# A change to a kernel

A Trainium2 kernel in Tile. Each change is traced through the code before it is run; then its result is given, and at the end why.

## The inputs

From the reference program:

~~~python
D_MODEL = 2048
BATCH = 1
SEQ = 128
DEPTH = 1
DEC_BATCH = 1
DEC_SEQ = 512
PAST_LEN = 128
GRID_W = 64
N_HEADS = 8
QK_NOPE_DIM = 128
ROPE_DIM = 64
V_DIM = 128
KV_RANK = 256
ATTN_W = N_HEADS * V_DIM
CONV_W = D_MODEL - ATTN_W
CONV_K = 3
Q_COLS = N_HEADS * (QK_NOPE_DIM + ROPE_DIM)
IN_COLS = Q_COLS + KV_RANK + ROPE_DIM + 3 * CONV_W
D_FF = -(-8 * D_MODEL // (3 * 256)) * 256
Q_BLOCK = 128
ROPE_THETA = 10000.0
EPS = 1e-6
kernel_name = "hybrid_mla_shortconv_diffusion_step"
_drawn_inputs = setup_inputs
def setup_inputs(seed: int = 0) -> dict:
    key = jax.random.key(seed)
    ks = jax.random.split(key, 24)
    f32 = jnp.float32
    def nrm(k, shape, s=1.0):
        return jax.random.normal(k, shape, f32) * s
    def gain(k, shape):
        return 1.0 + 0.05 * jax.random.normal(k, shape, f32)
    return {
        'x_prompt': nrm(ks[0], (BATCH, SEQ, D_MODEL)),
        'x_sample': nrm(ks[1], (DEC_BATCH, DEC_SEQ, D_MODEL)),
        'cache_ckv': nrm(ks[2], (DEC_BATCH, DEPTH, PAST_LEN, KV_RANK)),
        'cache_krope': nrm(ks[3], (DEC_BATCH, DEPTH, PAST_LEN, ROPE_DIM)),
        'c': nrm(ks[4], (DEC_BATCH, D_MODEL)),
        'c_ctx': nrm(ks[5], (D_MODEL,)),
        'w_ada': nrm(ks[6], (DEPTH, D_MODEL, 6 * D_MODEL), 0.5 * D_MODEL ** -0.5),
        'b_ada': nrm(ks[7], (DEPTH, 6 * D_MODEL), 0.02),
        'g_norm1': gain(ks[8], (DEPTH, D_MODEL)),
        'w_in': nrm(ks[9], (DEPTH, D_MODEL, IN_COLS), D_MODEL ** -0.5),
        'g_kv': gain(ks[10], (DEPTH, KV_RANK)),
        'w_uk': nrm(ks[11], (DEPTH, KV_RANK, N_HEADS, QK_NOPE_DIM), KV_RANK ** -0.5),
        'w_uv': nrm(ks[12], (DEPTH, KV_RANK, N_HEADS, V_DIM), KV_RANK ** -0.5),
        'w_conv': nrm(ks[13], (DEPTH, CONV_K, CONV_W), CONV_K ** -0.5),
        'g_attn_out': gain(ks[14], (DEPTH, ATTN_W)),
        'g_conv_out': gain(ks[15], (DEPTH, CONV_W)),
        'w_out': nrm(ks[16], (DEPTH, D_MODEL, D_MODEL), D_MODEL ** -0.5),
        'g_norm2': gain(ks[17], (DEPTH, D_MODEL)),
        'w_gate_up': nrm(ks[18], (DEPTH, D_MODEL, 2 * D_FF), D_MODEL ** -0.5),
        'w_down': nrm(ks[19], (DEPTH, D_FF, D_MODEL), D_FF ** -0.5),
        'g_final': gain(ks[20], (D_MODEL,)),
    }
def setup_inputs(seed=0):
    import zlib
    import numpy as np
    out = dict(_drawn_inputs(seed))
    spreads = {}
    factors = {'cache_krope': 3.351, 'g_attn_out': 5.654, 'g_conv_out': 5.62, 'g_norm2': 4.099}
    for name, (base, spread) in spreads.items():
        noise = np.random.default_rng([zlib.crc32(name.encode()), seed]).standard_normal(out[name].shape)
        drawn = base * np.exp(spread * noise) if base else spread * noise
        out[name] = __import__('jax').numpy.asarray(drawn.astype(out[name].dtype))
    for name, factor in factors.items():
        out[name] = (out[name] * factor).astype(out[name].dtype)
    return out
~~~

## The kernel

This version passes the check below. Parts that the changes do not touch are left out, as marked.

~~~python
from contextlib import ExitStack
import numpy as np
import concourse.bacc as bacc
import concourse.bass as bass
import concourse.tile as tile
from concourse import mybir
from concourse.bass_utils import run_bass_kernel_spmd
F32 = mybir.dt.float32
F32R = mybir.dt.float32r
AF = mybir.ActivationFunctionType
ALU = mybir.AluOpType
AX = mybir.AxisListType
P = 128
D = 2048
KT = D // P
NH = 8
NOPE = 128
ROPE = 64
KVR = 256
CW = 1024
DFF = 5632
NMID = DFF // P
CHUNK = 4
NU = KT // 4
ND_U = (NMID - CHUNK) // 4
WINDOW = KT // 2
S = 512
C = 128
QK = NOPE + ROPE
SCALE = QK ** -0.5
EPS = 1e-6
GRID_W = 64
NR, NT, ND = 57, 3, 6
NEARLY = 8
GROUPS = [(0,), (1,)] + [(k, k + 1) for k in range(2, KT, 2)]
RATES = (1.3, 0.0, 1.3, 0.0, 0.2)
PRODUCTS = (("p1", 0, "b11", 322), ("p2", 1, "b21", 322), ("p6", 5, "t2", 322), ("p7", 3, "t3", 322),
            ("p4", 2, "t4", 322), ("p5", 4, "n1", 320), ("p3", 6, "b22", 320))
LAG = 1
_OFF = {}
def _columns(*names):
    n = 0
    for name, w in names:
        _OFF[name] = (n, n + w)
        n += w
    return n
NFIRST = _columns(("bada1", 2 * 32), ("g1", 2 * KT), ("gkv", 2), ("ctx", 2 * P), ("ctxkr", P), ("sel", 4))
NCONST = _columns(("bada2", 2 * 64), ("g2", 2 * KT), ("gattn", 8), ("gconv", 8), ("gfin", KT), ("wconv", 24), ("ident", P))
def build(nc, a):
    with tile.TileContext(nc, schedule_with_timeline_sim=True) as tc, ExitStack() as es:
        pool = es.enter_context(tc.tile_pool(name="sb", bufs=1))
        dram = es.enter_context(tc.tile_pool(name="dr", bufs=1, space=bass.MemoryType.DRAM))
        _emit(nc, tc, pool, dram, a)
def _emit(nc, tc, pool, dram, a):
    V, A, T, G = nc.vector, nc.scalar, nc.tensor, nc.gpsimd
    psums = ExitStack()
    psum = psums.enter_context(tc.tile_pool(name="ps", bufs=1, space=bass.MemoryType.PSUM, reuse_waits="tile"))
    def R(dtype=F32, shape=(P, 2, 320), name="r"):
        return pool.tile(list(shape), dtype, name=name, tag="R", bufs=NR)
    def T1(dtype=F32, shape=(P, 2, 320), name="t1"):
        return pool.tile(list(shape), dtype, name=name, tag="T1", bufs=NT)
    def T2(dtype=F32, shape=(P, 2, 320), name="t2"):
        return pool.tile(list(shape), dtype, name=name, tag="T2", bufs=NT)
    def brief(n, name):
        return pool.tile([P, n], F32, name=name, tag="D", bufs=ND)
    def dr(name, shape):
        return dram.tile(list(shape), F32, name=name, tag=name, bufs=1)
    def tagged(tag, shape, bufs, dtype=F32):
        return pool.tile(list(shape), dtype, name=tag, tag=tag, bufs=bufs)
    def small(shape, name, bufs=2):
        return tagged(name, shape, bufs)
    def psA():
        return psum.tile([P, 2, 512], F32, name="psA", tag="psA", bufs=2)
    def psB():
        return psum.tile([P, 512], F32, name="psB", tag="psB", bufs=4)
    def sam(t):
        return t[:, :, 0:256]
    def pro(t):
        return t[:, :, 256:320]
    def row(t):
        return t[:, :, 0:320]
    def two(ap, n):
        return ap.rearrange("p (j n) -> p j n", j=2)
    PARTS = ((0, sam), (1, pro))
    def last_of(engine):
        return next(i for i in reversed(nc.cur_bb.bb.instructions) if i.engine == engine.engine)
    class after:
        def __init__(self, *ins):
            self.c = [tc.issue_after(i) for i in ins]
        def __enter__(self):
            for c in self.c:
                c.__enter__()
        def __exit__(self, *e):
            for c in self.c:
                c.__exit__(*e)
    def split(hi, lo, src):
        A.copy(hi, src)
        return V.tensor_tensor(lo, src, hi.bitcast(F32), op=ALU.subtract)
    def split_mul(hi, lo, src, s):
        A.mul(hi, src, s)
        V.scalar_tensor_tensor(lo, src, s, hi.bitcast(F32), op0=ALU.mult, op1=ALU.subtract)
    def load(src, shape):
        raw = tagged("wr", shape, 2)
        nc.sync.dma_start(raw, src)
        return raw
    def wsplit(raw):
        hi, lo = tagged("wh", raw.shape, 2, F32R), tagged("wl", raw.shape, 2, F32R)
        newest[V] = split(hi, lo, raw).ins
        background(2)
        return hi, lo
    def mm3(out, w, x, first, last, n=320, halves=(0, 1)):
        for i, (p, q) in enumerate(((0, 0), (0, 1), (1, 0))):
            for j in halves:
                newest[T] = T.matmul(out[:, j, 0:n], w[p], x[q][:, j, 0:n], start=first and i == 0, stop=last and i == 2).ins
    def fetch(dst, src):
        with after(newest[nc.sync]):
            newest[nc.sync] = nc.sync.dma_start(dst, src).ins
    newest = {}
    cc = pool.tile([P, KT, 2], F32, name="cc")
    newest[nc.sync] = nc.sync.dma_start(cc, a["cc"]).ins
    const = pool.tile([P, NCONST], F32, name="const")
    const1 = R(F32, (P, NFIRST))
    def cst(name, *dims):
        lo, hi = _OFF[name]
        ap = (const1 if name in ("bada1", "g1", "gkv", "ctx", "ctxkr", "sel") else const)[:, lo:hi]
        if len(dims) == 2:
            ap = ap.rearrange("p (a b) -> p a b", a=dims[0])
        return ap
    ident = cst("ident")
    bada = cst("bada2", 64, 2)
    ones = pool.tile([P, P], F32, name="ones")
    G.memset(ones, 1.0)
    eps = pool.tile([P, 1], F32, name="eps")
    G.memset(eps, EPS)
    sc = pool.tile([P, KT, 2], F32, name="sc")
    scp = R(F32, (P, KT, 32))
    G.memset(scp, 0.0)
    A.activation(sc, cc, AF.Silu)
    A.copy(scp[:, :, 0:2], sc)
    mod1 = pool.tile([P, KT, 2, 2], F32, name="mod1")
    mod2 = pool.tile([P, 64, 2], F32, name="mod2")
    def rstd(ssq, width, halves=(0, 1), out=None, wide=False):
        out = out or R()
        v, t = T2(), T1()
        pa = psA() if wide else None
        ps = {j: pa[:, j, 0:320] if wide else psB()[:, 0:320] for j in halves}
        for j in halves:
            T.matmul(ps[j], ones, ssq[:, j, :], start=True, stop=True)
        for j in halves:
            A.activation(t[:, j, :], ps[j], AF.Ln, bias=eps, scale=1.0 / width)
            V.tensor_scalar(v[:, j, :], ps[j], 1.0 / width, EPS, op0=ALU.mult, op1=ALU.add)
        hs = slice(halves[0], halves[-1] + 1)
        vv, tt, oo = v[:, hs, :], t[:, hs, :], out[:, hs, :]
        A.activation(oo, tt, AF.Exp, scale=-0.5)
        V.tensor_tensor(tt, oo, oo, op=ALU.mult)
        V.scalar_tensor_tensor(tt, tt, -0.5, vv, op0=ALU.mult, op1=ALU.mult)
        V.scalar_tensor_tensor(oo, tt, 1.5, oo, op0=ALU.add, op1=ALU.mult)
        return out
    def add_sq(acc, t, first, e=G):
        if first:
            A.activation(acc, t, AF.Square)
        else:
            q = T2()
            qv = q if len(t.shape) == 3 else q[:, 0, :]
            A.activation(qv, t, AF.Square)
            e.tensor_tensor(acc, acc, qv, op=ALU.add)
    def ada1(g):
        pb = psB()
        for q in range(4):
            if q % 2:
                ws = [R(F32, (P, 2, 256)) for _ in range(2)]
                for i in range(2):
                    fetch(ws[i], a["ada1"][g, q, :, 2 * i:2 * i + 2])
            else:
                w = tagged("wr", (P, 4, 256), 2)
                fetch(w, a["ada1"][g, q])
                ws = [w[:, 0:2], w[:, 2:4]]
            for i in range(2):
                for j in range(4):
                    T.matmul(pb[32 * j:32 * j + 32, 0:P], scp[:, 4 * q + 2 * i + j // 2, :],
                             ws[i][:, j // 2, (j % 2) * P:(j % 2 + 1) * P], start=q + i == 0, stop=q + i == 4)
        if g == 0:
            fetch(const1, a["const1"])
        ev = small([P, 256], "ev", 1)
        A.copy(ev[:, 0:P], pb[:, 0:P])
        T.matmul(pb[:, 256:260], ev[:, 0:P], cst("sel"), start=True, stop=True)
        b = cst("bada1").rearrange("p (s k v) -> p k s v", s=2, v=2)[:, g]
        V.tensor_tensor(mod1[:, g], two(pb[:, 256:260], 2), b, op=ALU.add)
        V.scalar_tensor_tensor(mod1[:, g, 1], mod1[:, g, 1], 1.0, cst("g1", KT, 2)[:, g, :], op0=ALU.add, op1=ALU.mult)
    def ada2(b):
        acc = [brief(512, "acc") for _ in range(2)]
        for q in range(8):
            ws = [brief(512, "aw") for _ in range(2)]
            for kk in range(2):
                nc.sync.dma_start(ws[kk], a["ada2"][b, q, :, kk])
            for kk in range(2):
                k = 2 * q + kk
                with after(newest[V]):
                    for v in range(2):
                        if k == 0:
                            V.tensor_scalar(acc[v], ws[kk], sc[:, k, v:v + 1], None, op0=ALU.mult)
                        else:
                            V.scalar_tensor_tensor(acc[v], ws[kk], sc[:, k, v:v + 1], acc[v],
                                                   op0=ALU.mult, op1=ALU.add)
                yield
        yield
        yield
        with after(newest[T]):
            pb = psB()
            for v in range(2):
                for j in range(4):
                    T.matmul(pb[32 * j:32 * j + 32, v * P:(v + 1) * P], ones[:, 0:32], acc[v][:, j * P:(j + 1) * P],
                             start=True, stop=True)
            ev = small([P, 256], "ev", 1)
            A.copy(ev, pb[:, 0:256])
        yield
        with after(newest[T]):
            for v in range(2):
                T.transpose(pb[:, 256 + v * P:256 + (v + 1) * P], ev[:, v * P:(v + 1) * P], ident)
            col = pb[:, 256:512].rearrange("p (v j x) -> p j v x", v=2, j=4)[:, :, :, 0]
            fs = slice(4 * b, 4 * b + 4)
            V.tensor_tensor(mod2[:, fs, :], col, bada[:, 4 * b:4 * b + 4, :], op=ALU.add)
            if 8 <= b < 12:
                g = cst("g2", KT, 2)[:, 4 * (b - 8):4 * (b - 8) + 4, :]
                V.scalar_tensor_tensor(mod2[:, fs, :], mod2[:, fs, :], 1.0, g, op0=ALU.add, op1=ALU.mult)
    def ada2_steps():
        prev = iter(())
        for b in (0, 1, 2, 3, 4, 8, 5, 9, 6, 10, 7, 11, 12, 13, 14, 15):
            gen = ada2(b)
            for _ in range(16):
                next(gen)
                next(prev, None)
                yield b
            prev = gen
        for _ in prev:
            yield b
    steps = ada2_steps()
    credit = [0.0, 0.0]
    def background(n):
        credit[0] += n * credit[1]
        while credit[0] >= 1:
            credit[0] -= 1
            next(steps, None)
    def rest_of_background():
        for _ in steps:
            pass
    def modulate(xk, sh, sc_):
        hi, lo = R(F32R, (P, 2, 322)), R(F32R, (P, 2, 322))
        for v, f in PARTS:
            split_mul(f(hi), f(lo), f(xk), sc_[:, v:v + 1])
        split(hi[:, :, 320:322], lo[:, :, 320:322], sh.unsqueeze(2).broadcast_to([P, 2, 2]))
        return hi, lo
    def scaled(ps, r, out=None):
        t, c2 = out or T1(), small([P, 2], "c2", 3)
        V.tensor_tensor(t, row(ps), r, op=ALU.mult)
        V.tensor_copy(c2, ps[:, :, 320])
        return t, c2
    def finish(ps, r, out=None):
        t, c2 = scaled(ps, r)
        o = R() if out is None else None
        for v, f in PARTS:
            A.activation(f(o) if out is None else out[v], f(t), AF.Identity, bias=c2[:, v:v + 1])
        return o
    hs = []
    part = [None] * NEARLY
    ssq = R()
    for k in GROUPS[0]:
        ada1(k)
    for gi, ks in enumerate(GROUPS):
        ws = {}
        for k in ks:
            x = T1()
            fetch(x, a["x"][k])
            raw = [R(F32, (P, 4, P)) for _ in range(2)]
            for i in range(2):
                fetch(raw[i], a["w_early"][k][:, 4 * i:4 * i + 4])
            hs.append(modulate(x, mod1[:, k, 0], mod1[:, k, 1]))
            add_sq(ssq, x, k == 0)
            ws[k] = [tagged(n, (P, NEARLY, P), 2, F32R) for n in ("wh", "wl")]
            for i in range(2):
                newest[V] = split(*(t[:, 4 * i:4 * i + 4, :] for t in ws[k]), raw[i]).ins
        if gi + 1 < len(GROUPS):
            for k in GROUPS[gi + 1]:
                ada1(k)
        for m in range(NEARLY):
            ps = psA()
            for k in ks:
                mm3(ps, [t[:, m, :] for t in ws[k]], hs[k], k == ks[0], k == ks[-1], 322)
            if gi == 0:
                part[m] = R(F32, (P, 2, 322))
                V.tensor_copy(part[m], ps[:, :, 0:322])
            else:
                V.tensor_tensor(part[m], ps[:, :, 0:322], part[m], op=ALU.add)
    r1 = rstd(ssq, D)
    nc.sync.dma_start(const, a["const"])
    cos, sin = R(F32, (P, 2, 256)), R(F32, (P, 2, 256))
    nc.sync.dma_start(cos, a["rope"][0])
    nc.sync.dma_start(sin, a["rope"][1])
    def rope(p):
        o, t = R(), T2(F32, (P, 2, 256))
        V.tensor_tensor(sam(o), sam(p), cos, op=ALU.mult)
        for q in range(4):
            i, o_ = 32 * q, 32 * (q ^ 1)
            V.tensor_tensor(t[o_:o_ + 32], sam(p)[i:i + 32], sin[i:i + 32], op=ALU.mult)
        V.tensor_tensor(sam(o), sam(o), t, op=ALU.add)
        A.copy(pro(o), pro(p))
        return o
    ckv_h, ckv_l = [R(F32R, (P, 640)) for _ in range(2)], [R(F32R, (P, 640)) for _ in range(2)]
# ... lines 309 to 313 left out
    def early_ckv():
        ps = [finish(part[i], r1) for i in range(2)]
        q = R()
        add_sq(q, ps[0], True)
        add_sq(q, ps[1], False, V)
        rk = rstd(q, KVR)
        ctx = cst("ctx", 2, P)
        for i in range(2):
            n = T1()
            V.scalar_tensor_tensor(n, ps[i], cst("gkv")[:, i:i + 1], rk, op0=ALU.mult, op1=ALU.mult)
            split(ckv_h[i][:, 0:128], ckv_l[i][:, 0:128], ctx[:, i, :])
            split(two(ckv_h[i][:, 128:640], 256), two(ckv_l[i][:, 128:640], 256), sam(n))
            A.copy(two(ckvp[:, i, :], 64), pro(n))
        nc.scalar.dma_start(a["o_ckv"], ckvp)
    def early_kr():
        ko = rope(finish(part[2], r1))
        split(kr_h[:, 0:128], kr_l[:, 0:128], cst("ctxkr"))
        split(two(kr_h[:, 128:640], 256), two(kr_l[:, 128:640], 256), sam(ko))
        for i in range(2):
            G.memset(krp[i], 0.0)
            A.copy(two(krp[i][64 * i:64 * i + 64, :], 64), pro(ko)[64 * i:64 * i + 64])
        nc.scalar.dma_start(a["o_kr"], krp[0][0:64, :])
    def early_qr():
        qr.append(rope(finish(part[3 + len(qr)], r1)))
    def early_qn():
        qn.append(finish(part[7], r1))
    early = [early_ckv, early_kr, early_qr, early_qr, early_qr, early_qr, early_qn]
    def proj(w, xs, pieces=(0, 1), n=320):
        ps = psA()
        lo, hi = 8 * pieces[0], 8 * pieces[-1] + 8
        raw = load(w[:, lo:hi], (P, hi - lo, P))
        for k in range(hi - lo):
            if k % 8 == 0:
                ws = wsplit(raw[:, k:k + 8, :])
            mm3(ps, [t[:, k % 8, :] for t in ws], xs[k], k == 0, k == hi - lo - 1, n)
        return ps
    def seq(t):
        return two(t[:, 0:S], 256), two(t[:, S:640], 64)
    credit[1] = RATES[0]
    wcv = cst("wconv", 8, 3)
    conv = [dr(f"conv{c}", (P, 640)) for c in range(8)]
    cssq = R()
    for c in range(8):
        z, y = T2(F32, (P, 640)), T2(F32, (P, 640))
        finish(proj(a["w_rest"][3 * c], hs, n=322), r1, seq(z))
        t, c2 = scaled(proj(a["w_rest"][3 * c + 1], hs, n=322), r1)
        for v, f in PARTS:
            V.scalar_tensor_tensor(seq(z)[v], f(t), c2[:, v:v + 1], seq(z)[v], op0=ALU.add, op1=ALU.mult)
        A.mul(y, z, wcv[:, c, 1:2])
        for lo, hi in ((0, S), (S, 640)):
            V.scalar_tensor_tensor(y[:, lo + 1:hi], z[:, lo:hi - 1], wcv[:, c, 0:1], y[:, lo + 1:hi],
                                   op0=ALU.mult, op1=ALU.add)
            V.scalar_tensor_tensor(y[:, lo:hi - 1], z[:, lo + 1:hi], wcv[:, c, 2:3], y[:, lo:hi - 1],
                                   op0=ALU.mult, op1=ALU.add)
        t, c2 = scaled(proj(a["w_rest"][3 * c + 2], hs, n=322), r1, R())
        for v, f in PARTS:
            V.scalar_tensor_tensor(f(t), f(t), c2[:, v:v + 1], seq(y)[v], op0=ALU.add, op1=ALU.mult)
        nc.scalar.dma_start(two(conv[c], 320), t)
        if early:
            early.pop(0)()
# ... lines 374 to 378 left out
    def kv_pair(pr):
        raw = load(a["w_kv"][pr], (P, 2, 2, 256))
        both = wsplit(raw)
        uk, uv = [t[:, 0] for t in both], [t[:, 1] for t in both]
        pk = R(F32, (P, 5, C))
        def keys(e):
            cs = slice(e * P, (e + 1) * P)
            ps = psA()
            for r in range(2):
                mm3(ps, [t[:, r, cs] for t in uk], (two(ckv_h[r], 320), two(ckv_l[r], 320)), r == 0, r == 1)
            kh, kl = R(F32R), R(F32R)
            split(kh, kl, row(ps))
# ... lines 391 to 418 left out
    def q_split(h):
        pr, e = h // 2, h % 2
        qh, ql, qs = R(F32R, (P, S)), R(F32R, (P, S)), R(F32R, (P, S))
        split_mul(two(qh, 256), two(ql, 256), sam(qn[h]), SCALE)
        a0, b0 = 64 * e, 64 * (1 - e)
        split_mul(two(qs[a0:a0 + 64, :], 256), two(qs[b0:b0 + 64, :], 256), sam(qr[pr])[a0:a0 + 64], SCALE)
        qp = small([P, C], "qnp")
        A.mul(two(qp, 64), pro(qn[h]), SCALE)
        return qh, ql, qs, qp
    anchor = []
    def softmax(s, p):
        nm, sm = small([P, 1], "nm", 3), small([P, 1], "sm", 3)
        i = V.tensor_reduce(nm, s, axis=AX.XY if len(s.shape) == 3 else AX.X, op=ALU.max, negate=True)
        anchor[:] = [A.activation(p, s, AF.Exp, bias=nm, accum_out=sm).ins, i.ins]
        V.reciprocal(sm, sm)
        V.tensor_scalar(p, p, sm, None, op0=ALU.mult)
# ... lines 435 to 484 left out
    def gain(t, g):
        hl = R(F32R), R(F32R)
        split_mul(*hl, t, g)
        return hl
# ... lines 489 to 511 left out
    def add_gated(ps, r, m):
        t = T1()
        V.tensor_tensor(t, row(ps), r, op=ALU.mult)
        for v, f in PARTS:
            V.scalar_tensor_tensor(f(x1[m]), f(t), mod2[:, m, v:v + 1], f(x1[m]), op0=ALU.mult, op1=ALU.add)
# ... lines 517 to 519 left out
    with after(*late):
# ... lines 521 to 525 left out
        for m in range(KT):
# ... lines 527 to 533 left out
            if m == 12:
                with after(newest[T]):
                    ra = rstd(assq, CW, out=assq)
    del nv
    def splits(xs, n, wide):
        (b1, b2), e = xs, G if wide else V
        ta, tb = T1(F32, (P, 2, n)), T2(F32, (P, 2, n))
        e.tensor_tensor(ta[:, 0], b1[:, 1], b2[:, 1], op=ALU.subtract)
        e.tensor_tensor(ta[:, 1], b1[:, 1], b1[:, 0], op=ALU.subtract)
        e.tensor_tensor(tb[:, 0], b2[:, 1], ta[:, 1], op=ALU.subtract)
        e.tensor_tensor(tb[:, 1], b2[:, 0], tb[:, 0], op=ALU.subtract)
        out = {}
        one = R(F32R, (P, 2, n))
        split(one[:, 0], one[:, 1], b1[:, 0])
        out["b11"] = one[:, 0], one[:, 1]
        for t, names in ((b2, ("b21", "b22")), (ta, ("t3", "n1")), (tb, ("t2", "t4"))):
            hi, lo = R(F32R, (P, 2, n)), R(F32R, (P, 2, n))
            split(hi, lo, t)
            for k, name in enumerate(names):
                out[name] = hi[:, k], lo[:, k]
        return out
    ssq = R()
# ... lines 556 to 558 left out
    for m in range(KT):
        add_gated(proj(a["w_out"][m], na, (1,)), ra, m)
        add_sq(ssq, x1[m], m == 0, G if m < KT - 2 else V)
        u = (T1 if m % 2 else T2)(F32, (P, 2, 322))
        for v, f in PARTS:
            A.mul(f(u), f(x1[m]), mod2[:, 32 + m, v:v + 1])
        G.tensor_copy(u[:, 0, 320:322], mod2[:, 16 + m, :])
        G.memset(u[:, 1, 320:322], 0.0)
        nc.scalar.dma_start(two(x1d[m], 320), x1[m])
        us.append(u)
        if m % 2:
            hs.append(splits(us, 322, False))
            us = []
    del na, x1
    r2 = rstd(ssq, D, wide=True)
    psums.close()
    psum = psums.enter_context(tc.tile_pool(name="ps8", bufs=1, space=bass.MemoryType.PSUM, reuse_waits="tile"))
    def psB():
        return psum.tile([P, 512], F32, name="bank", tag="bank", bufs=8)
    def weights(src):
        q = tagged("wr", (P, 2, 8, P), 2)
        nc.sync.dma_start(q[:, :, 0:4, :], src)
        V.tensor_tensor(q[:, :, 4:6, :], q[:, :, 1:4:2, :], q[:, :, 0:1, :].broadcast_to([P, 2, 2, P]), op=ALU.add)
        V.tensor_tensor(q[:, :, 6, :], q[:, :, 5, :], q[:, :, 1, :], op=ALU.add)
        V.tensor_tensor(q[:, :, 7, :], q[:, :, 6, :], q[:, :, 2, :], op=ALU.add)
        hi, lo = tagged("wh", (P, 2, 7, P), 2, F32R), tagged("wl", (P, 2, 7, P), 2, F32R)
        newest[V] = split(hi, lo, q[:, :, 1:8, :]).ins
        background(2)
        return hi, lo
    def seven(units):
        ps = {}
        for u, (src, xs) in enumerate(units):
            w = weights(src)
            for name, i, x, n in PRODUCTS:
                if u == 0:
                    ps[name] = psB()
                n = min(n, xs[0][x][0].shape[-1])
                for kp in range(2):
                    for t, (p, q) in enumerate(((0, 0), (0, 1), (1, 0))):
                        newest[T] = T.matmul(ps[name][:, 0:n], w[p][:, kp, i, :], xs[kp][x][q][:, 0:n],
                                             start=u + kp + t == 0, stop=u == len(units) - 1 and kp + t == 3).ins
        return ps
    mid = [dr(f"mid{i}", (P, 640)) for i in range(NMID)]
    credit[1] = RATES[4]
    for i in range(NMID):
        ps = seven([(a["w_gu"][i, u], hs[2 * u:2 * u + 2]) for u in range(NU)])
        e0, e1 = T1(F32, (P, 2, 322)), T2(F32, (P, 2, 322))
        g, up = T1(F32, (P, 2, 322)), T2(F32, (P, 2, 322))
        t, u2, u3, u4 = e0[:, 0], e0[:, 1], e1[:, 0], e1[:, 1, 0:320]
        A.copy(t, ps["p1"][:, 0:322])
        V.tensor_tensor(g[:, 0], ps["p2"][:, 0:322], t, op=ALU.add)
        V.tensor_tensor(u2, t, ps["p6"][:, 0:322], op=ALU.subtract)
        V.tensor_tensor(u3, u2, ps["p7"][:, 0:322], op=ALU.subtract)
        V.tensor_tensor(up[:, 0], ps["p4"][:, 0:322], u3, op=ALU.subtract)
        V.tensor_tensor(u4, u2[:, 0:320], ps["p5"][:, 0:320], op=ALU.subtract)
        V.tensor_tensor(up[:, 1, 0:320], ps["p5"][:, 0:320], u3[:, 0:320], op=ALU.subtract)
        V.tensor_tensor(g[:, 1, 0:320], ps["p3"][:, 0:320], u4, op=ALU.add)
        G.tensor_tensor(row(g), row(g), r2, op=ALU.mult)
        G.tensor_tensor(row(up), row(up), r2, op=ALU.mult)
        for v, f in PARTS:
            A.activation(f(g), f(g), AF.Silu, bias=g[:, 0, 320 + v:321 + v])
            V.scalar_tensor_tensor(f(up), f(up), up[:, 0, 320 + v:321 + v], f(g), op0=ALU.add, op1=ALU.mult)
        nc.scalar.dma_start(two(mid[i], 320), row(up))
    del hs, r2
    rest_of_background()
    y = [[dr(f"y{mp}_{i}", (P, 640)) for i in range(2)] for mp in range(KT // 2)]
    there = {}
    visits = 2 * (ND_U - 1) + WINDOW
    for n in range(visits):
        mp = n % (KT // 2)
        first = n < KT // 2
        if n % 2 == 0 and n // 2 < ND_U:
            xs = []
            for k in range(2):
                bs = T1(), T2()
                for e in range(2):
                    nc.sync.dma_start(bs[e], two(mid[4 * (n // 2) + 2 * k + e], 320))
                xs.append(splits(bs, 320, True))
            there[n // 2] = xs
        units = [u for u in there if 2 * u <= n < 2 * u + WINDOW]
        ps = seven([(a["w_down"][u, n - 2 * u], there[u]) for u in units])
        for u in units:
            if n == 2 * u + WINDOW - 1:
                del there[u]
        ps = {k: p[:, 0:320] for k, p in ps.items()}
        ya, yb = T1(), T2()
        t, u2, u3, u4 = (brief(320, x) for x in ("e0", "e1", "e2", "e3"))
        A.copy(t, ps["p1"])
        V.tensor_tensor(u2, t, ps["p6"], op=ALU.subtract)
        if first:
            V.tensor_tensor(ya[:, 0], ps["p2"], t, op=ALU.add)
        else:
            for i, yt in enumerate((ya, yb)):
                nc.sync.dma_start(yt, two(y[mp][i], 320))
            G.tensor_tensor(ya[:, 0], ya[:, 0], t, op=ALU.add)
            V.tensor_tensor(ya[:, 0], ps["p2"], ya[:, 0], op=ALU.add)
        V.tensor_tensor(u3, u2, ps["p7"], op=ALU.subtract)
        if first:
            V.tensor_tensor(yb[:, 0], ps["p4"], u3, op=ALU.subtract)
            V.tensor_tensor(yb[:, 1], ps["p5"], u3, op=ALU.subtract)
            V.tensor_tensor(u4, u2, ps["p5"], op=ALU.subtract)
            V.tensor_tensor(ya[:, 1], ps["p3"], u4, op=ALU.add)
        else:
            G.tensor_tensor(yb, yb, u3.unsqueeze(1).broadcast_to([P, 2, 320]), op=ALU.subtract)
            V.tensor_tensor(u4, u2, ps["p5"], op=ALU.subtract)
            V.tensor_tensor(yb[:, 0], ps["p4"], yb[:, 0], op=ALU.add)
            V.tensor_tensor(yb[:, 1], ps["p5"], yb[:, 1], op=ALU.add)
            G.tensor_tensor(ya[:, 1], ya[:, 1], u4, op=ALU.add)
            V.tensor_tensor(ya[:, 1], ps["p3"], ya[:, 1], op=ALU.add)
        for i, yt in enumerate((ya, yb)):
            nc.scalar.dma_start(two(y[mp][i], 320), yt)
    x1 = [None] * KT
    for n in range(visits - KT // 2, visits):
        for i in range(2):
            m = 2 * (n % (KT // 2)) + i
            x1[m], t = R(), (T1 if i else T2)()
            nc.sync.dma_start(x1[m], two(x1d[m], 320))
            nc.sync.dma_start(t, two(y[m // 2][i], 320))
            for v, f in PARTS:
                V.scalar_tensor_tensor(f(x1[m]), f(t), mod2[:, 48 + m, v:v + 1], f(x1[m]), op0=ALU.mult, op1=ALU.add)
    mids = []
    for i in range(CHUNK):
        t = (T1 if i % 2 else T2)()
        nc.sync.dma_start(t, two(mid[NMID - CHUNK + i], 320))
        mids.append((R(F32R), R(F32R)))
        split(*mids[i], t)
    ws = []
    for mp in range(8):
        raw = tagged("wr", (P, 2, CHUNK, P), 2)
        nc.sync.dma_start(raw, a["w_tail"][mp])
        for e in range(2):
            ws.append((R(F32R, (P, CHUNK, P)), R(F32R, (P, CHUNK, P))))
            split(*ws[-1], raw[:, e])
    def rstd_tokens(ssq, n):
        ps, c = psB(), n // P
        v, t, y = (small([P, 3], s)[:, 0:c] for s in ("rv", "rt", "ry"))
        col = ps[:, n:n + c]
        for i in range(c):
            T.matmul(col[:, i:i + 1], ssq[:, i * P:(i + 1) * P], ones[:, 0:1], start=True, stop=True)
        A.activation(t, col, AF.Sqrt, bias=eps, scale=1.0 / D)
        V.tensor_scalar(v, col, 1.0 / D, EPS, op0=ALU.mult, op1=ALU.add)
        V.reciprocal(y, t)
        V.tensor_tensor(t, y, y, op=ALU.mult)
        V.scalar_tensor_tensor(t, t, -0.5, v, op0=ALU.mult, op1=ALU.mult)
        V.scalar_tensor_tensor(y, t, 1.5, y, op0=ALU.add, op1=ALU.mult)
        for i in range(c):
            T.matmul(ps[:, i * P:(i + 1) * P], y[:, i:i + 1].broadcast_to([P, P]), ident, start=True, stop=True)
        return ps[:, 0:n]
    def out_y(ms, cs, n, off, rf):
        o = brief(len(ms) * n, "o").rearrange("p (m n) -> p m n", m=len(ms))
        for i, m in enumerate(ms):
            V.scalar_tensor_tensor(two(o[:, i], n // 2), x1[m][:, :, cs], cst("gfin")[:, m:m + 1], two(rf, n // 2),
                                   op0=ALU.mult, op1=ALU.mult)
        nc.sync.dma_start(a["o_y"][:, ms[0]:ms[-1] + 1, off:off + n], o)
    rf = None
    for c0, c1, off in ((128, 320, 0), (0, 128, 384)):
        n = 2 * (c1 - c0)
        fssq = brief(n, "fssq")
        for m in range(KT):
            pb = psB()
            for kk in range(CHUNK):
                for i, (p, q) in enumerate(((0, 0), (0, 1), (1, 0))):
                    T.matmul(two(pb[:, 0:n], n // 2), ws[m][p][:, kk, :], mids[kk][q][:, :, c0:c1],
                             start=kk + i == 0, stop=kk == CHUNK - 1 and i == 2)
            newest[T] = last_of(T)
            for v, lo, hi in ((0, c0, min(c1, 256)), (1, 256, c1)):
                if lo < hi:
                    xo = x1[m][:, :, lo:hi]
                    V.scalar_tensor_tensor(xo, two(pb[:, 0:n], n // 2)[:, :, lo - c0:hi - c0], mod2[:, 48 + m, v:v + 1], xo,
                                           op0=ALU.mult, op1=ALU.add)
            sq = two(fssq if m == 0 else T2(F32, (P, n)), n // 2)
            A.activation(sq, x1[m][:, :, c0:c1], AF.Square)
            newest[V] = last_of(V)
            if m:
                e = V if m > KT - 3 else G
                e.tensor_tensor(two(fssq, n // 2), two(fssq, n // 2), sq, op=ALU.add)
            if off and m == 2:
                with after(newest[T]):
                    rf = rstd_tokens(last, 384)
            if off and 4 <= m < KT - 2:
                with after(newest[V]):
                    for i in range((m - 4) * KT // 10, (m - 3) * KT // 10):
                        out_y([i], slice(128, 320), 384, 0, rf)
        last = fssq
    rf = rstd_tokens(last, 256)
    for ms in ([0], [1], [2, 3], [4, 5], [6, 7], [8, 9], [10, 11], [12, 13], [14], [15]):
        out_y(ms, slice(0, 128), 256, 384, rf)
    psums.close()
def _cols(w, m):
    return np.ascontiguousarray(w.reshape(KT, P, m, P).transpose(2, 1, 0, 3))
def _blocks(w):
    return np.stack([w[..., 0, 1, :], w[..., 0, 0, :], w[..., 1, 0, :], w[..., 1, 1, :]], axis=-2)
def _feat(v):
    return v.reshape(-1, P).T
def _select():
    s = np.zeros((P, 4), np.float32)
    for j in range(4):
        for v in range(2):
            s[32 * j + v, 2 * (j % 2) + v] = 1.0
    return s
def _tables():
    rows = S // GRID_W
    row = np.repeat(np.arange(rows, dtype=np.float32), GRID_W)
    col = np.tile(np.arange(GRID_W, dtype=np.float32), rows)
    nf = ROPE // 4
    inv = np.float32(10000.0) ** (-np.arange(nf, dtype=np.float32) / np.float32(nf))
    ang = np.concatenate([row[:, None] * inv, col[:, None] * inv], axis=-1).astype(np.float32)
    cos, sin = np.cos(ang).T, np.sin(ang).T
    return np.ascontiguousarray(np.stack([np.concatenate([cos] * 4), np.concatenate([sin, -sin] * 2)])
                                .reshape(2, P, 2, 256).astype(np.float32))
def _arrays(i):
    i = {k: np.asarray(v) for k, v in i.items()}
    d = {}
    xs, xp = i["x_sample"][0], i["x_prompt"][0]
    x = np.concatenate([xs[:256], xp[:64], xs[256:], xp[64:]])
    d["x"] = np.ascontiguousarray(x.T.reshape(KT, P, 2, 320))
    dup = lambda v: np.repeat(_feat(v)[:, :, None], 2, axis=2).reshape(P, -1)
    ctxT = i["cache_ckv"][0, 0].T
    krT = i["cache_krope"][0, 0].T
# ... lines 778 to 787 left out
        np.eye(P, dtype=np.float32),
# ... lines 789 to 818 left out
_OUTS = {"o_y": (P, KT, S + C), "o_ckv": (P, 2, C), "o_kr": (ROPE, C)}
def kernel(**inputs):
    arrays = _arrays(inputs)
    nc = bacc.Bacc("TRN2", target_bir_lowering=False, num_devices=1, dynamic_dma_scratch_size=1024)
    aps = {n: nc.dram_tensor(n, v.shape, F32, kind="ExternalInput").ap() for n, v in arrays.items()}
    for n, s in _OUTS.items():
        aps[n] = nc.dram_tensor(n, s, F32, kind="ExternalOutput").ap()
# ... lines 826 to 835 left out
~~~

## The check

Each version is built for the chip and then run in the instruction-level simulator with its race detector on. The run must end, and the outputs must be finite and agree with the reference within bounds. A version can fail by a data race, a semaphore race, a deadlock, NaN or inf, wrong values, a read of memory that it has not written, or a refusal by the build. The simulator fills memory that was never written with NaN and refuses most reads of bytes that still belong to an earlier tile. Tile gives a tile its slot at its first write; tiles of one tag take their slots in the order in which the code first writes them, while other ready work may be reordered; a deadlock over slots is found when the kernel is built.

## Change 1, to the kernel above

~~~diff
--- before.py
+++ after.py
@@ -30,7 +30,10 @@
 SCALE = QK ** -0.5
 EPS = 1e-6
 GRID_W = 64
-NR, NT, ND = 57, 3, 6
+NR = 57
+FIRST = dict(T1=4, T2=3, D=6, wr=4, wh=3, wl=3)
+SECOND = dict(T1=3, T2=2, D=2, wr=2, wh=3, wl=3)
+THIRD = dict(T1=4, T2=4, D=10, wr=3)
 NEARLY = 8
 GROUPS = [(0,), (1,)] + [(k, k + 1) for k in range(2, KT, 2)]
 RATES = (1.3, 0.0, 1.3, 0.0, 0.2)
@@ -53,20 +56,21 @@
         _emit(nc, tc, pool, dram, a)
 def _emit(nc, tc, pool, dram, a):
     V, A, T, G = nc.vector, nc.scalar, nc.tensor, nc.gpsimd
-    psums = ExitStack()
+    brief_pools, psums = ExitStack(), ExitStack()
+    bpool, bufs = brief_pools.enter_context(tc.tile_pool(name="first", bufs=1, reuse_waits="tile")), FIRST
     psum = psums.enter_context(tc.tile_pool(name="ps", bufs=1, space=bass.MemoryType.PSUM, reuse_waits="tile"))
     def R(dtype=F32, shape=(P, 2, 320), name="r"):
         return pool.tile(list(shape), dtype, name=name, tag="R", bufs=NR)
     def T1(dtype=F32, shape=(P, 2, 320), name="t1"):
-        return pool.tile(list(shape), dtype, name=name, tag="T1", bufs=NT)
+        return bpool.tile(list(shape), dtype, name=name, tag="T1", bufs=bufs["T1"])
     def T2(dtype=F32, shape=(P, 2, 320), name="t2"):
-        return pool.tile(list(shape), dtype, name=name, tag="T2", bufs=NT)
+        return bpool.tile(list(shape), dtype, name=name, tag="T2", bufs=bufs["T2"])
     def brief(n, name):
-        return pool.tile([P, n], F32, name=name, tag="D", bufs=ND)
+        return bpool.tile([P, n], F32, name=name, tag="D", bufs=bufs["D"])
     def dr(name, shape):
         return dram.tile(list(shape), F32, name=name, tag=name, bufs=1)
-    def tagged(tag, shape, bufs, dtype=F32):
-        return pool.tile(list(shape), dtype, name=tag, tag=tag, bufs=bufs)
+    def tagged(tag, shape, n=None, dtype=F32):
+        return bpool.tile(list(shape), dtype, name=tag, tag=tag, bufs=n or bufs[tag])
     def small(shape, name, bufs=2):
         return tagged(name, shape, bufs)
     def psA():
@@ -100,11 +104,11 @@
         A.mul(hi, src, s)
         V.scalar_tensor_tensor(lo, src, s, hi.bitcast(F32), op0=ALU.mult, op1=ALU.subtract)
     def load(src, shape):
-        raw = tagged("wr", shape, 2)
+        raw = tagged("wr", shape)
         nc.sync.dma_start(raw, src)
         return raw
     def wsplit(raw):
-        hi, lo = tagged("wh", raw.shape, 2, F32R), tagged("wl", raw.shape, 2, F32R)
+        hi, lo = tagged("wh", raw.shape, dtype=F32R), tagged("wl", raw.shape, dtype=F32R)
         newest[V] = split(hi, lo, raw).ins
         background(2)
         return hi, lo
@@ -172,7 +176,7 @@
                 for i in range(2):
                     fetch(ws[i], a["ada1"][g, q, :, 2 * i:2 * i + 2])
             else:
-                w = tagged("wr", (P, 4, 256), 2)
+                w = tagged("wr", (P, 4, 256))
                 fetch(w, a["ada1"][g, q])
                 ws = [w[:, 0:2], w[:, 2:4]]
             for i in range(2):
@@ -181,7 +185,7 @@
                              ws[i][:, j // 2, (j % 2) * P:(j % 2 + 1) * P], start=q + i == 0, stop=q + i == 4)
         if g == 0:
             fetch(const1, a["const1"])
-        ev = small([P, 256], "ev", 1)
+        ev = T2(F32, (P, 256), "ev")
         A.copy(ev[:, 0:P], pb[:, 0:P])
         T.matmul(pb[:, 256:260], ev[:, 0:P], cst("sel"), start=True, stop=True)
         b = cst("bada1").rearrange("p (s k v) -> p k s v", s=2, v=2)[:, g]
@@ -190,7 +194,7 @@
     def ada2(b):
         acc = [brief(512, "acc") for _ in range(2)]
         for q in range(8):
-            ws = [brief(512, "aw") for _ in range(2)]
+            ws = [T1(F32, (P, 512), "aw") if bufs is SECOND else brief(512, "aw") for _ in range(2)]
             for kk in range(2):
                 nc.sync.dma_start(ws[kk], a["ada2"][b, q, :, kk])
             for kk in range(2):
@@ -211,7 +215,7 @@
                 for j in range(4):
                     T.matmul(pb[32 * j:32 * j + 32, v * P:(v + 1) * P], ones[:, 0:32], acc[v][:, j * P:(j + 1) * P],
                              start=True, stop=True)
-            ev = small([P, 256], "ev", 1)
+            ev = T2(F32, (P, 256), "ev")
             A.copy(ev, pb[:, 0:256])
         yield
         with after(newest[T]):
@@ -223,9 +227,9 @@
             if 8 <= b < 12:
                 g = cst("g2", KT, 2)[:, 4 * (b - 8):4 * (b - 8) + 4, :]
                 V.scalar_tensor_tensor(mod2[:, fs, :], mod2[:, fs, :], 1.0, g, op0=ALU.add, op1=ALU.mult)
-    def ada2_steps():
+    def ada2_steps(blocks):
         prev = iter(())
-        for b in (0, 1, 2, 3, 4, 8, 5, 9, 6, 10, 7, 11, 12, 13, 14, 15):
+        for b in blocks:
             gen = ada2(b)
             for _ in range(16):
                 next(gen)
@@ -234,7 +238,7 @@
             prev = gen
         for _ in prev:
             yield b
-    steps = ada2_steps()
+    steps = ada2_steps((0, 1, 2, 3, 4, 8, 5, 9, 6, 10, 7, 11))
     credit = [0.0, 0.0]
     def background(n):
         credit[0] += n * credit[1]
@@ -271,14 +275,11 @@
         for k in ks:
             x = T1()
             fetch(x, a["x"][k])
-            raw = [R(F32, (P, 4, P)) for _ in range(2)]
-            for i in range(2):
-                fetch(raw[i], a["w_early"][k][:, 4 * i:4 * i + 4])
+            raw = tagged("wr", (P, NEARLY, P))
+            fetch(raw, a["w_early"][k])
             hs.append(modulate(x, mod1[:, k, 0], mod1[:, k, 1]))
             add_sq(ssq, x, k == 0)
-            ws[k] = [tagged(n, (P, NEARLY, P), 2, F32R) for n in ("wh", "wl")]
-            for i in range(2):
-                newest[V] = split(*(t[:, 4 * i:4 * i + 4, :] for t in ws[k]), raw[i]).ins
+            ws[k] = wsplit(raw)
         if gi + 1 < len(GROUPS):
             for k in GROUPS[gi + 1]:
                 ada1(k)
@@ -340,12 +341,11 @@
     early = [early_ckv, early_kr, early_qr, early_qr, early_qr, early_qr, early_qn]
     def proj(w, xs, pieces=(0, 1), n=320):
         ps = psA()
-        lo, hi = 8 * pieces[0], 8 * pieces[-1] + 8
-        raw = load(w[:, lo:hi], (P, hi - lo, P))
-        for k in range(hi - lo):
-            if k % 8 == 0:
-                ws = wsplit(raw[:, k:k + 8, :])
-            mm3(ps, [t[:, k % 8, :] for t in ws], xs[k], k == 0, k == hi - lo - 1, n)
+        for i in pieces:
+            ws = wsplit(load(w[:, 8 * i:8 * i + 8], (P, 8, P)))
+            for k in range(8):
+                mm3(ps, [t[:, k, :] for t in ws], xs[8 * (i - pieces[0]) + k], k == 0 and i == pieces[0],
+                    k == 7 and i == pieces[-1], n)
         return ps
     def seq(t):
         return two(t[:, 0:S], 256), two(t[:, S:640], 64)
@@ -573,18 +573,19 @@
     r2 = rstd(ssq, D, wide=True)
     psums.close()
     psum = psums.enter_context(tc.tile_pool(name="ps8", bufs=1, space=bass.MemoryType.PSUM, reuse_waits="tile"))
+    rest_of_background()
+    brief_pools.close()
+    steps = ada2_steps((12, 13, 14, 15))
+    bpool, bufs = brief_pools.enter_context(tc.tile_pool(name="second", bufs=1, reuse_waits="tile")), SECOND
     def psB():
         return psum.tile([P, 512], F32, name="bank", tag="bank", bufs=8)
     def weights(src):
-        q = tagged("wr", (P, 2, 8, P), 2)
+        q = tagged("wr", (P, 2, 8, P))
         nc.sync.dma_start(q[:, :, 0:4, :], src)
         V.tensor_tensor(q[:, :, 4:6, :], q[:, :, 1:4:2, :], q[:, :, 0:1, :].broadcast_to([P, 2, 2, P]), op=ALU.add)
         V.tensor_tensor(q[:, :, 6, :], q[:, :, 5, :], q[:, :, 1, :], op=ALU.add)
         V.tensor_tensor(q[:, :, 7, :], q[:, :, 6, :], q[:, :, 2, :], op=ALU.add)
-        hi, lo = tagged("wh", (P, 2, 7, P), 2, F32R), tagged("wl", (P, 2, 7, P), 2, F32R)
-        newest[V] = split(hi, lo, q[:, :, 1:8, :]).ins
-        background(2)
-        return hi, lo
+        return wsplit(q[:, :, 1:8, :])
     def seven(units):
         ps = {}
         for u, (src, xs) in enumerate(units):
@@ -602,12 +603,11 @@
     credit[1] = RATES[4]
     for i in range(NMID):
         ps = seven([(a["w_gu"][i, u], hs[2 * u:2 * u + 2]) for u in range(NU)])
-        e0, e1 = T1(F32, (P, 2, 322)), T2(F32, (P, 2, 322))
-        g, up = T1(F32, (P, 2, 322)), T2(F32, (P, 2, 322))
-        t, u2, u3, u4 = e0[:, 0], e0[:, 1], e1[:, 0], e1[:, 1, 0:320]
-        A.copy(t, ps["p1"][:, 0:322])
-        V.tensor_tensor(g[:, 0], ps["p2"][:, 0:322], t, op=ALU.add)
-        V.tensor_tensor(u2, t, ps["p6"][:, 0:322], op=ALU.subtract)
+        e, g, up = T1(F32, (P, 2, 322)), T1(F32, (P, 2, 322)), T2(F32, (P, 2, 322))
+        u2, u3, u4 = e[:, 0], e[:, 1], e[:, 0, 0:320]
+        A.copy(u2, ps["p1"][:, 0:322])
+        V.tensor_tensor(g[:, 0], ps["p2"][:, 0:322], u2, op=ALU.add)
+        V.tensor_tensor(u2, u2, ps["p6"][:, 0:322], op=ALU.subtract)
         V.tensor_tensor(u3, u2, ps["p7"][:, 0:322], op=ALU.subtract)
         V.tensor_tensor(up[:, 0], ps["p4"][:, 0:322], u3, op=ALU.subtract)
         V.tensor_tensor(u4, u2[:, 0:320], ps["p5"][:, 0:320], op=ALU.subtract)
@@ -641,32 +641,22 @@
             if n == 2 * u + WINDOW - 1:
                 del there[u]
         ps = {k: p[:, 0:320] for k, p in ps.items()}
-        ya, yb = T1(), T2()
-        t, u2, u3, u4 = (brief(320, x) for x in ("e0", "e1", "e2", "e3"))
-        A.copy(t, ps["p1"])
-        V.tensor_tensor(u2, t, ps["p6"], op=ALU.subtract)
-        if first:
-            V.tensor_tensor(ya[:, 0], ps["p2"], t, op=ALU.add)
-        else:
-            for i, yt in enumerate((ya, yb)):
-                nc.sync.dma_start(yt, two(y[mp][i], 320))
-            G.tensor_tensor(ya[:, 0], ya[:, 0], t, op=ALU.add)
-            V.tensor_tensor(ya[:, 0], ps["p2"], ya[:, 0], op=ALU.add)
+        u2, u3, ya, yb = brief(320, "u2"), brief(320, "u3"), T1(), T2()
+        A.copy(u2, ps["p1"])
+        V.tensor_tensor(ya[:, 0], ps["p2"], u2, op=ALU.add)
+        V.tensor_tensor(u2, u2, ps["p6"], op=ALU.subtract)
         V.tensor_tensor(u3, u2, ps["p7"], op=ALU.subtract)
-        if first:
-            V.tensor_tensor(yb[:, 0], ps["p4"], u3, op=ALU.subtract)
-            V.tensor_tensor(yb[:, 1], ps["p5"], u3, op=ALU.subtract)
-            V.tensor_tensor(u4, u2, ps["p5"], op=ALU.subtract)
-            V.tensor_tensor(ya[:, 1], ps["p3"], u4, op=ALU.add)
-        else:
-            G.tensor_tensor(yb, yb, u3.unsqueeze(1).broadcast_to([P, 2, 320]), op=ALU.subtract)
-            V.tensor_tensor(u4, u2, ps["p5"], op=ALU.subtract)
-            V.tensor_tensor(yb[:, 0], ps["p4"], yb[:, 0], op=ALU.add)
-            V.tensor_tensor(yb[:, 1], ps["p5"], yb[:, 1], op=ALU.add)
-            G.tensor_tensor(ya[:, 1], ya[:, 1], u4, op=ALU.add)
-            V.tensor_tensor(ya[:, 1], ps["p3"], ya[:, 1], op=ALU.add)
+        V.tensor_tensor(yb[:, 0], ps["p4"], u3, op=ALU.subtract)
+        V.tensor_tensor(u2, u2, ps["p5"], op=ALU.subtract)
+        V.tensor_tensor(yb[:, 1], ps["p5"], u3, op=ALU.subtract)
+        V.tensor_tensor(ya[:, 1], ps["p3"], u2, op=ALU.add)
         for i, yt in enumerate((ya, yb)):
-            nc.scalar.dma_start(two(y[mp][i], 320), yt)
+            if first:
+                nc.gpsimd.dma_start(two(y[mp][i], 320), yt)
+            else:
+                nc.gpsimd.dma_start(two(y[mp][i], 320), yt, accum_op=ALU.add)
+    brief_pools.close()
+    bpool, bufs = brief_pools.enter_context(tc.tile_pool(name="third", bufs=1, reuse_waits="tile")), THIRD
     x1 = [None] * KT
     for n in range(visits - KT // 2, visits):
         for i in range(2):
@@ -684,7 +674,7 @@
         split(*mids[i], t)
     ws = []
     for mp in range(8):
-        raw = tagged("wr", (P, 2, CHUNK, P), 2)
+        raw = tagged("wr", (P, 2, CHUNK, P))
         nc.sync.dma_start(raw, a["w_tail"][mp])
         for e in range(2):
             ws.append((R(F32R, (P, CHUNK, P)), R(F32R, (P, CHUNK, P))))
@@ -744,6 +734,7 @@
     for ms in ([0], [1], [2, 3], [4, 5], [6, 7], [8, 9], [10, 11], [12, 13], [14], [15]):
         out_y(ms, slice(0, 128), 256, 384, rf)
     psums.close()
+    brief_pools.close()
 def _cols(w, m):
     return np.ascontiguousarray(w.reshape(KT, P, m, P).transpose(2, 1, 0, 3))
 def _blocks(w):
~~~

### Trace

1. Hunks in order.
- Constants: `NT`, `ND` go; `FIRST`, `SECOND`, `THIRD` set slot counts per phase.
- `bpool`/`bufs`: T1, T2, D, `wr`, `wh`, `wl` and the smalls move to a pool replaced twice.
- `load`, `wsplit`, `ada1`: counts come from `bufs`; `ev` moves from its own tag to T2.
- `ada2`: under `SECOND` the `aw` tiles come from T1 instead of D; `ev` from T2.
- `ada2_steps(blocks)`: twelve blocks first, then 12 to 15 after the switch.
- Early groups: one `wr` tile and `wsplit` in place of two R tiles.
- `proj`: one load per piece of 8.
- After `r2`: drain, close, open "second" with T1=3, T2=2, D=2.
- `weights`: ends in `wsplit`.
- Gate/up: one `e` tile, with `u4` on `u2`'s bytes.
- Down: y is accumulated in DRAM by `accum_op`; fewer D tiles. Then "third".
- `w_tail` takes `wr` from `THIRD`; last close.

2. Names. `bpool`, `bufs`, `steps` and `psB` are rebound in `_emit` itself, so the closures `T1`, `brief`, `tagged`, `background` see the new values. `small(..., bufs=2)` passes its number as `n`. The old `rest_of_background()` after `del hs, r2` drains blocks 12 to 15 before the down phase. `mod2` columns 48 to 63 come from blocks 12 to 15 and are read only in the third phase. Closed by that drain.

3. `proj`. For `pieces=(1,)`, `xs[8 * (i - pieces[0]) + k]` gives 0 to 7; for (0, 1) it gives 0 to 15; `first` is at k=0 of the first piece and `last` at k=7 of the last piece. These are the old indices. Early loop: `wsplit` returns (P, 8, P) tiles, and `credit[1]` is still 0.0, so no background step runs. Closed.

4. Gate/up arithmetic. `u2`=p1; g0=p2+p1; `u2`=p1-p6; `u3`=`u2`-p7; up0=p4-`u3`; `u4`=`u2`-p5 in place; up1=p5-`u3`; g1=p3+`u4`. This equals the old form, and `u3` is made before `u2` is overwritten. Closed for values.

5. Down. `ya` and `yb` hold the same formulas as the old `first` branch; later visits add them to `y[mp][i]`. The accumulate is issued from GpSimd, which the Trainium skill's DMA page requires for accumulate. That page also warns that an accumulate beside another access of the same bytes needs a wait on the earlier semaphore. `y` is a Tile DRAM tile, visits to one `mp` are 8 apart, and Tile emits the semaphores for tracked accesses. The first visit writes plainly, so bytes exist before the first addition. D has `u2`, `u3` only: 2 slots, released each visit. No fault appears.

6. D slots in the second phase. Question: can D=2 carry the overlap of two `ada2` blocks? Each block holds `acc = [brief(512, "acc") for _ in range(2)]`, two D slots, until its `ones` matmuls read them. In `ada2` the q loop yields 8*2=16 times. In `ada2_steps` block 12 gets its 16 calls and becomes `prev`. Step 17 runs `next(gen)` for block 13: two `aw` DMAs, then at k=0 `V.tensor_scalar(acc[v], ...)`, the first write of acc13. Only then does `next(prev, None)` take block 12 to its first bare `yield`. Step 18 takes it to the second. Step 19 emits `T.matmul(... acc[v] ...)` for block 12. So acc13's first write precedes acc12's reader in the code, while acc12 fills both D slots. With D=6 there was room (2+2+2). Now the k=0 writes must wait for the step-19 matmuls.

7. That alone is not a cycle, since other ready work may go ahead. Question: can the step-19 matmuls go ahead of everything that waits? They stand under `with after(newest[T])`, so on TensorE they follow the newest product matmul of that moment. `wsplit` calls `background(2)` at rate 0.2, 0.4 credit per call, with four calls per gate/up iteration (NU=4). Two steps are exactly 5 calls. If step 17 falls in unit u of iteration i, step 19 falls in unit u+1 of iteration i+1, or unit 0 of i+2 when u=3. With zero starting credit: step 17 is at call 43 (iteration 10, unit 2), step 18 at call 45 (iteration 11, unit 0), step 19 at call 48 (iteration 11, unit 3). Leftover credit shifts all three and changes no gap beyond rounding by at most a call.

8. Check of that rounding: step n falls at call ceil((n-c)/0.4); (19-17)/0.4 is the integer 5, so the gap is 5 for exact arithmetic. A float slip of one call to 4 would give unit u of i+1, harmful unless u=0. The zero-credit case has u=2.

9. So `newest[T]` at step 19 is the last matmul of `p3` in a unit of iteration i+1, and all seven products of i+1 must already have banks. The "bank" tag has 8. Iteration i holds 7; `p1` of i+1 takes the eighth, and `p2` of i+1 takes `p1` of i after `A.copy(u2, ps["p1"]...)`. The next, `p6`, needs `p2` of i released, whose reader is `V.tensor_tensor(g[:, 0], ps["p2"][:, 0:322], u2, ...)`, or `p6` of i, whose reader overwrites `u2` and must follow that same read. Both need g of iteration i to have its T1 slot.

10. T1 in iteration i, 3 slots, in first-write order: aw13_0, aw13_1 (step 17, inside `seven`), then `e`, then `g`. Once earlier tiles are gone, the two `aw` and `e` fill all three. Which can be released for `g`?
- aw13_0: its readers are the k=0 writes into acc13, waiting for acc12.
- aw13_1: its readers accumulate into acc13 after that, at step 18.
- `e`: `V.tensor_tensor(g[:, 0], ..., u2)` reads it, and that instruction writes `g`.
None can go.

11. The ring: g of i waits for a T1 slot; aw13_0 waits for the acc13 writes; acc13 waits for acc12's D slots; these wait for the step-19 matmuls; these wait on TensorE for `p3` of i+1; that waits for banks of iteration i; those wait for g of i. Could reordering break it? The `after` edge fixes the TensorE order, first writes of T1, D and "bank" follow code order, and `pb` of step 19 also stands behind the seven banks of i+1. No link is a matter of timing. The gate/up loop has 44 iterations, 176 calls, about 70 steps, so step 17 is certainly reached inside it.

12. Was the ring absent before? With D=6, acc13 had its own slots, and `aw` did not share T1 with `e` and `g`. In the first phase of the new code D=6 still holds acc, acc and aw, and `aw` comes from D. The ring needs both halves of `SECOND`, so it begins there.

13. Remaining places. Down `splits`: T1 holds `bs[0]` and `ta`, T2 holds `bs[1]` and `tb`: 2 each, within 3 and 2. Third phase: `o` tiles up to 512 floats with D=10, `wr`=3; nothing stands out. Space: a full total cannot be formed, since allocations in left-out lines count; the phase sums (about 71 to 76 KB beside R) are near the old one.

14. Weighing: the accumulating DMA and the in-place `u2` hold. The slot ring among T1, D and the PSUM banks at the hand-over from block 12 to block 13 is met on every schedule and, being over slots, is expected when the kernel is built. Forecast: deadlock.

Verdict before the run: it deadlocks (chance of passing: 6 in 100).

### Result

The version deadlocked.

~~~text
DeadlockException: Deadlock detected!
Tile acc_13585 (needed by I-13591, InstTensorScalarPtr from kernel.py::205) is waiting for a slot of tag 'D' of pool 'second' (bufs=2); all of that tag's slots are held by acc_11229, acc_11230.
Tile t1_13798 (needed by I-13801, InstTensorTensor from kernel.py::609) is waiting for a slot of tag 'T1' of pool 'second' (bufs=3); all of that tag's slots are held by aw_13587, aw_13588, t1_13797.
Tile bank_13838 (needed by I-13839, InstMatmult from kernel.py::599) is waiting for a slot of tag 'bank' (without tag= or offset=, a tile's tag is its name) of pool 'ps8' (bufs=8); all of that tag's slots are held by bank_13600, bank_13607, bank_13614, bank_13621, bank_13628, bank_13635, bank_13824, bank_13831.
Tile wr_14124 (needed by I-14125, InstDMACopy from kernel.py::584) is waiting for a slot of tag 'wr' (without tag= or offset=, a tile's tag is its name) of pool 'second' (bufs=2); all of that tag's slots are held by wr_13992, wr_14066.
Tile wh_13997 (needed by I-13999, InstTensorCopy from kernel.py::101) is waiting for a slot of tag 'wh' (without tag= or offset=, a tile's tag is its name) of pool 'second' (bufs=3); all of that tag's slots are held by wh_13820, wh_13878, wh_13946.
If the tiles on a line above must be live at the same time, raise bufs= for their tag or give some of them another tag.
  line 817, in kernel: build(nc, aps)
  line 53, in build: with tile.TileContext(nc, schedule_with_timeline_sim=True) as tc, ExitStack() as es:
~~~

## Trying a fix

Steps 6 to 11 found it. `acc_13585` is block 13's, `acc_11229` and `acc_11230` are block 12's; `t1_13798` is `g`, behind `aw_13587`, `aw_13588` and `e` (`t1_13797`); `bank_13838` is short as in step 9. The `wr` and `wh` lines are backlog. Block 13 must start after block 12's matmuls.

~~~diff
--- before.py
+++ after.py
@@ -231,4 +231,7 @@
         prev = iter(())
         for b in blocks:
+            if bufs is SECOND:
+                for _ in prev:
+                    yield b
             gen = ada2(b)
             for _ in range(16):
~~~

In the second phase a block is finished before the next writes `acc`, so D=2 suffices. In code order T1 holds at most one pending `aw`, `e` and `g`; T2 holds `ev` and `up`; banks hold `pb` and seven products. Steps grow from 67 to 76, and the drain after `del hs, r2` takes those beyond about 70. No space is added. The hidden risks are the accumulating DMAs and the third pool, which this run had not judged. Chance of passing: 80 in 100.

The patched version passed the check.

The pass confirms the ring and the cure: the next `acc` is first written after the last one's readers. It also clears the accumulating DMAs and the third pool for this check; nothing was run on a chip. To move only block 13's `acc` writes behind those matmuls, with its two `aw` tiles still written before `e` and `g`, would leave the ring: the two `aw` and `e` would still hold the three T1 slots. Other cures are possible, such as two more D slots, if the space allows. The patch gives up the overlap of one block's tail with the next block's loads in the second phase.

## Why change 1 failed

The deciding rule is the stated one on slots: tiles of one tag are first written in code order, and a slot is free only after its tile's last use. When that use is queued by an `after` edge behind work that waits for the new tile, no reordering helps. The original kernel overlapped its blocks too; `ND` = 6 and `aw` in D kept its T1 out of the ring.

On a chip. The build stops while the instructions are being ordered, so no program exists and nothing reaches a chip.

The trace in hindsight. Right, by the right cause. Steps 6 to 11 decided it: D pair, T1 trio, banks, the `after` edge; the message repeats each slot wait, including `p6` as the first product without a bank; the `after` edge is read from the code. Step 13's "phase sums (about 71 to 76 KB beside R)" is false, without effect: it fits the first two pools, but the third sums to 53,248 bytes before smalls. Step 7's zero-credit example put block 13's start in unit 2. The ids (acc and `aw` just before that iteration's seven banks, of which six are printed, spaced by 7 from 13600, so that `p1`'s would be 13593) suggest unit 0. That is the very case in which step 8 says a gap of four calls would do no harm. The deadlock therefore settles that doubt: the gap was not four. The patched version changed the order of the blocks alone and passed, which bears out steps 5 and 14 on the accumulating DMA and the in-place `u2`.

To carry over. When a change lowers the slot count of a tag whose tiles overlap between interleaved generators, or moves their feeders into a tag the main loop uses, check whether the generator's release is emitted before the first write that needs its slot. If it is not, follow the slot waits through each shared tag and each `after` edge back to that release.
